# A change to a kernel

A Trainium2 kernel in raw Bass. Each change is traced through the code before it is run; then its result is given, and at the end why.

## The inputs

From the reference program:

~~~python
D_MODEL = 1024
BATCH = 1
SEQ = 512
DEPTH = 1
N_MEM = 256
D_MIX = D_MODEL
POOL_WIDTH = D_MIX // 2
POOL_WINDOWS = (2, 4, 8, 16)
POOL_GROUPS = len(POOL_WINDOWS)
POOL_GROUP_DIM = POOL_WIDTH // POOL_GROUPS
SGU_WIDTH = D_MIX - POOL_WIDTH
SGU_HEADS = 4
SGU_HEAD_DIM = SGU_WIDTH // SGU_HEADS
CHUNK = 128
D_IN_PROJ = POOL_WIDTH + 2 * SGU_WIDTH
XATTN_HEADS = 4
XATTN_HEAD_DIM = D_MODEL // XATTN_HEADS
D_FF = 2816
CONV_WIDTH = 3
EPS = 1e-6
ATTN_HEADS = 8
HEAD_DIM = 64
ATTN_WIDTH = ATTN_HEADS * HEAD_DIM
CONV_WIDTH_2 = D_MODEL - ATTN_WIDTH
CONV_KERNEL = 31
FFN_KERNEL = 3
BLOCK_Q = 128
IN_WIDTH = 3 * ATTN_WIDTH + 2 * CONV_WIDTH_2
_drawn_inputs = setup_inputs
def setup_inputs(seed=0):
    out = dict(first_inputs(seed))
    for name, value in second_inputs(seed + 1).items():
        if name != "x":
            out[name + "_2"] = value
    return out
def setup_inputs(seed=0):
    import zlib
    import numpy as np
    out = dict(_drawn_inputs(seed))
    spreads = {}
    factors = {'sgu_g': 3.735,
     'sgu_b': 2.856,
     'norm_xattn_g': 8.0,
     'mem_norm_g': 7.955,
     'conv_b': 4.377,
     'norm1_g_2': 5.606,
     'q_norm_g_2': 8.0,
     'k_norm_g_2': 8.0,
     'conv_dw_b_2': 8.0,
     'conv_ln_g_2': 24.484,
     'conv_ln_b_2': 47.431,
     'norm2_g_2': 5.4,
     'ffn_dw_b_2': 31.167,
     'norm_ffn_g': 3.893}
    for name, (base, spread) in spreads.items():
        noise = np.random.default_rng([zlib.crc32(name.encode()), seed]).standard_normal(out[name].shape)
        drawn = base * np.exp(spread * noise) if base else spread * noise
        out[name] = __import__('jax').numpy.asarray(drawn.astype(out[name].dtype))
    for name, factor in factors.items():
        out[name] = (out[name] * factor).astype(out[name].dtype)
    return out
~~~

## The kernel

This version passes the check below. Parts that the changes do not touch are left out, as marked.

~~~python
from contextlib import ExitStack
import concourse.bass as bass
import numpy as np
from concourse import mybir
F32 = mybir.dt.float32
F32R = mybir.dt.float32r
ACT = mybir.ActivationFunctionType
ALU = mybir.AluOpType
AX = mybir.AxisListType
P = 128
D = 1024
DT = D // P
SEQ = 512
ST = SEQ // P
MEM = 256
MT = MEM // P
FF = 2816
FT = FF // P
# ... lines 19 to 23 left out
HD = 64
TAPS = 31
# ... lines 26 to 28 left out
AUX = 4
# ... lines 30 to 42 left out
X_SCORES = (6, 4)
X_VALUES = 2
# ... lines 45 to 57 left out
QK = V2 + 4
# ... lines 59 to 61 left out
USE_LAG = 4
# ... lines 63 to 72 left out
NORM_MIX, NORM_MEM, NORM_XATTN, NORM_FFN, NORM_ONE, NORM_FINAL, NORM_TWO = range(7)
# ... lines 74 to 97 left out
def build(nc, a_mem, a_x, a_cols, a_mats, a_corr, a_w, a_out):
    ctx = ExitStack()
    with ctx:
        def sb(name, shape, dt=F32):
            return ctx.enter_context(nc.sbuf_tensor(name, shape, dt))
        def sem(name):
            return ctx.enter_context(nc.semaphore(name))
# ... lines 105 to 138 left out
        def x_value_part(half, hd, m, d):
            at = (hd % 2) * 2 * P + d * P
            return half[:, 4 + 2 * (hd // 2) + m, at:at + P]
# ... lines 142 to 145 left out
        q2 = units(0, 4).rearrange("p (m t) -> p m t", t=SEQ)
        k2 = units(4, 4).rearrange("p (m t) -> p m t", t=SEQ)
# ... lines 148 to 153 left out
        cols = sb("cols", [P, N_COLS])
        corr = sb("corr", [P, 4, PAD])
        gain_12 = sb("gain_12", [P, DT])
        square_12 = sb("square_12", [P, DT])
        ident = sb("ident", [P, P])
        ones = sb("ones", [P, 1])
        pair_ones = sb("pair_ones", [P, P])
        eps_q = sb("eps_q", [P, 1])
        eps_one = sb("eps_one", [P, 1])
        minus_half = sb("minus_half", [P, 8])
        mask_incl = sb("mask_incl", [P, P])
        far_below = sb("far_below", [P, P])
        ident_r = sb("ident_r", [P, P], F32R)
        far_below_r = sb("far_below_r", [P, P], F32R)
        neg_ones = sb("neg_ones", [P, P])
        with nc.sbuf_tensor("squares", [P, 5 * SEQ], F32) as squares:
            pass
        squares_r = sb("squares_r", [P, 5 * SEQ], F32R)
        k1_hi = squares_r[:, 0:4 * SEQ].rearrange("p (m t) -> p m t", t=MEM)
        k1_lo = rounded_units(0, 4).rearrange("p (m t) -> p m t", t=MEM)
        stick_last = squares[:, 2 * SEQ:2 * SEQ + STICK]
        sq = squares[:, 0:2 * SEQ].rearrange("p (a t) -> p a t", t=SEQ)
        ssq = squares[:, 2 * SEQ:4 * SEQ].rearrange("p (a t) -> p a t", t=SEQ)
# ... lines 177 to 182 stand in the diff
        tiny = sb("tiny", [P, 4, 8])
        top = sb("top", [P, XH, ST])
        rsum = sb("rsum", [P, XH, ST])
        ps = ctx.enter_context(nc.psum_tensor("ps", [P, 8, SEQ], F32))
        def col(name, k):
            return cols[:, bass.ds(COLS[name] + k, 1)]
        loaded_mem0, loaded_mem1 = sem("loaded_mem0"), sem("loaded_mem1")
        loaded_x = [sem(f"loaded_x{i}") for i in range(5)]
        loaded_first, first_hi, loaded_gains = sem("loaded_first"), sem("first_hi"), sem("loaded_gains")
        loaded_cols, loaded_mats = sem("loaded_cols"), sem("loaded_mats")
        w_loaded = [sem(f"w_loaded{s}") for s in range(RING)]
        w_hi_ready, w_lo_half, w_lo_ready = sem("w_hi_ready"), sem("w_lo_half"), sem("w_lo_ready")
        blocks_done, banks_freed = sem("blocks_done"), sem("banks_freed")
        consts0, consts, rounded, gain_ready = sem("consts0"), sem("consts"), sem("rounded"), sem("gain_ready")
        vstep = sem("vstep")
        tile_hi, tile_lo = sem("tile_hi"), sem("tile_lo")
        sq_ready, sq_added, sq_weighted = sem("sq_ready"), sem("sq_added"), sem("sq_weighted")
        summed, copied = sem("summed"), sem("copied")
        sums_ready, var_ready, rcol_ready = sem("sums_ready"), sem("var_ready"), sem("rcol_ready")
        spread_ready, spread_copied = sem("spread_ready"), sem("spread_copied")
        y_hi_ready, y_lo_ready = sem("y_hi_ready"), sem("y_lo_ready")
        v_scaled, v_gelu, v_var, v_rstd, v_shift, v_centred, vn_ready = (
            sem(n) for n in ("v_scaled", "v_gelu", "v_var", "v_rstd", "v_shift", "v_centred", "vn_ready"))
        u_gelu, pooled, pool_done, z_done, sgu_masked = (sem(n) for n in ("u_gelu", "pooled", "pool_done", "z_done", "sgu_masked"))
        sgu_bias_in, sgu_prod = sem("sgu_bias_in"), sem("sgu_prod")
        x_scores, x_top, x_exp, x_probs, x_turned, x_turned_hi, x_turned_lo, x_out, x_v_hi, x_v_lo = (
            sem(n) for n in ("x_scores", "x_top", "x_exp", "x_probs", "x_turned", "x_turned_hi", "x_turned_lo", "x_out", "x_v_hi",
                                 "x_v_lo"))
# ... lines 211 to 217 stand in the diff
            sem(n) for n in ("ln_sum", "ln_sums", "ln_xc", "ln_log", "ln_rstd", "ln_norm", "ln_silu"))
        v2_ready, v2_first, v2_shifted, v2_steps = (sem(n) for n in ("v2_ready", "v2_first", "v2_shifted", "v2_steps"))
        qk_square, ln_square, ln_added, ln_total_ready = (sem(n) for n in ("qk_square", "ln_square", "ln_added", "ln_total_ready"))
        final_done = sem("final_done")
        stored = sem("stored")
        TILES = ((0, 0, 512), (1, 0, 384), (2, 0, 256), (1, 384, 128))
        AT = (0, 512, 1024, 896)
        STICKS = 6
        SCANS = (3, 2, 0, 1)
        def stick_of(hd):
            n = hd % STICKS
# ... lines 229 to 234 stand in the diff
        VALUE_BANK = (6, 6, 6, 0)
        LN_BANK = 6
        OUT2_FIRST_BANK = 7
        ln_total = squares[:, 0:SEQ]
        CONV_BANK = (6, 7)
        mem_bc = final_bc[:, 0:MEM]
        def out_bank(first, m):
            return OUT2_FIRST_BANK if first + m == WOUT2 else m % RING
        def x_loaded(m):
            return loaded_x[m if m < 2 else 1 + m // 2]
# ... lines 245 to 249 left out
        def _(sp):
# ... lines 251 to 270 left out
            weights(((2 * RING, FFN1 + FFN_BLOCKS - DT, BLK), (FFN1 + FFN_BLOCKS - DT, GLU, FFN_CHUNKS[-1] * P),
                     (GLU, QK + RING, BLK)))
            for s in range(RING):
# ... lines 274 to 279 left out
                sp.wait_ge(w_lo_ready, QK + s + 1)
                sp.dma_start(w_raw[:, s, :], a_w[QK + RING + s]).then_inc(w_loaded[s], 16)
            weights(((WOUT2, BLOCKS - DT, BLK), (BLOCKS - DT, BLOCKS, FFN_CHUNKS[-1] * P)))
            last_down = ffn_plan(FFN2)[-1][3]
            for m in range(DT):
                sp.wait_ge(banks_freed, last_down + m + 1 - USE_LAG)
# ... lines 286 to 288 left out
        def _(pool):
# ... lines 290 to 294 left out
            def weights_lo_for(first, n):
                n = min(n, BLOCKS - RING - first)
                if n > 0:
                    with pool.Fori(0, n // RING) as i:
                        for s in range(RING):
                            pool.wait_ge(blocks_done, i * RING + (first + s + 1))
                            weights_lo(i * RING + (first + s + RING), s)
            def rstd(n, sizes=ST, at=0):
                pool.wait_ge(var_ready, n + 1)
                nc.gpsimd.tensor_tensor(rcol[:, n, 0:sizes], var[:, at:at + sizes], minus_half[:, 0:sizes],
                                        ALU.pow).then_inc(rcol_ready, 1)
            for t, value in ((ident, 0.0), (ones, 1.0), (pair_ones, 1.0), (minus_half, -0.5), (mask_incl, 1.0),
                             (far_below, 0.0), (neg_ones, -1.0),
                             (eps_q, HD * EPS), (eps_one, EPS)):
                nc.gpsimd.memset(t[:], value).then_inc(consts0, 1)
            pool.wait_ge(consts0, 9)
# ... lines 311 to 314 left out
            select(pair_ones[:, 0:HD], ALU.is_ge, 0.0, HD - 1, 0, -1)
            select(pair_ones[:, HD:P], ALU.is_ge, 0.0, -HD, 0, 1)
# ... lines 317 to 321 left out
            def weights_lo_next(b):
                pool.wait_ge(blocks_done, b + 1)
# ... lines 324 to 331 left out
            nc.gpsimd.tensor_tensor(tiny[:, 0, 0:ST], tiny[:, 1, 0:ST], minus_half[:, 0:ST], ALU.pow).then_inc(v_rstd, 1)
# ... lines 333 to 339 left out
            rstd(NORM_ONE)
            rstd(NORM_FINAL, at=ST)
            for b in range(GLU, V2 + 4):
                weights_lo_next(b)
                if b == GLU:
                    nc.gpsimd.memset(v2_before[0:1, 0, :], 0.0).then_inc(v2_first, 1)
                if b < V2 and (b - GLU) % 2 == 0:
                    i = (b - GLU) // 2
                    pool.wait_ge(glu_sig, i + 1)
                    nc.gpsimd.tensor_tensor(k2[:, i, :], k2[:, i, :], rstd_bc[:], ALU.mult).then_inc(glu_gate, 1)
                m = b - GLU - 3
                if m == 0:
# ... lines 352 to 358 stand in the diff
            for i in range(1, 4):
                pool.wait_ge(ln_sum, (2 if i == 1 else 4) * (TAPS - 1))
                if i > 1:
                    pool.wait_ge(ln_added, i - 1)
                nc.gpsimd.tensor_tensor(ln_total, conv[:, 0, :] if i == 1 else ln_total, conv[:, i, :],
                                        ALU.add).then_inc(ln_added if i < 3 else ln_total_ready, 1)
            weights_lo_for(WOUT2, FFN2 - WOUT2)
            rstd(NORM_TWO)
            weights_lo_for(FFN2, FFN_BLOCKS)
        @block.scalar
        def _(act):
            act.dma_start(cols[:, 0:GAINS], a_cols[:, 0:GAINS]).then_inc(loaded_gains, 16)
            def weights_hi(b, s, use):
                if b >= RING:
                    act.wait_ge(blocks_done, b + 1 - RING)
                act.wait_ge(w_loaded[s], 16 * (use + 1))
                nc.scalar.activation(w_hi[:, s, :], w_raw[:, s, :], ACT.Copy).then_inc(w_hi_ready, 1)
# ... lines 376 to 379 left out
            def weights_hi_loop(i, first, s):
                act.wait_ge(blocks_done, i * RING + (first + s + 1))
                act.wait_ge(w_loaded[s], i * 16 + 16 * (first // RING + 2))
                nc.scalar.activation(w_hi[:, s, :], w_raw[:, s, :], ACT.Copy).then_inc(w_hi_ready, 1)
# ... lines 384 to 389 left out
            def square(src, gain, n):
                if n >= 2:
                    act.wait_ge(sq_added, n - 1)
                nc.scalar.activation(sq[:, n % 2, 0:src.shape[1]], src, ACT.Square, scale=gain).then_inc(sq_ready, 1)
            def split_gain(dst, src, gain):
                nc.scalar.activation(dst, src, ACT.Copy, scale=gain).then_inc(tile_hi, 1)
            def residual(first, norm, gain):
                for m in range(DT):
                    new = ps[:, out_bank(first, m), :]
                    act.wait_ge(summed, R0[norm] + m + 1)
                    nc.scalar.activation(h[:, m, :], new, ACT.Copy).then_inc(copied, 1)
# ... lines 401 to 404 left out
            def ffn(first, both):
# ... lines 406 to 409 left out
                for first_b, n, pair0, down in ffn_plan(first):
                    with act.Fori(0, n // 2) as i:
                        for j in range(2):
                            s, pair = 2 * j, i * 2 + (pair0 + j)
                            for v in range(2 if both else 1):
                                act.wait_ge(f_scaled, pair * 2 + (s0 + v + 1))
                                nc.scalar.activation(acc[:, s + v, :], ps[:, s + v, :], ACT.Identity,
                                                     scale=col(w, pair + (2 * n_w + v * FT)),
                                                     bias=col(b, pair + v * FT)).then_inc(f_base, 1)
                            weights_hi_loop(i, first_b, s)
                            act.wait_ge(banks_freed, i * RING + (first_b + s + 1 - USE_LAG))
                            nc.scalar.activation(acc[:, s, :], acc[:, s, :], ACT.Silu).then_inc(f_silu, 1)
                            act.wait_ge(f_prod, pair + (f0 + 1))
                            nc.scalar.activation(y_hi[:, bass.ds(i * 2 + j, 1), :].rearrange("p a t -> p (a t)"),
                                                 prod[:, j, :], ACT.Copy).then_inc(y_hi_ready, 1)
# ... lines 425 to 433 left out
            nc.scalar.activation(w_hi[:, 0, 0:SEQ], w_raw[:, 0, 0:SEQ], ACT.Copy).then_inc(first_hi, 1)
# ... lines 435 to 437 left out
            nc.scalar.activation(w_hi[:, 0, SEQ:BLK], w_raw[:, 0, SEQ:BLK], ACT.Copy).then_inc(w_hi_ready, 1)
# ... lines 439 to 460 left out
            for b in range(4, INU[0]):
                weights_hi_for(b)
                if b == 6:
                    act.wait_ge(v_shift, 1)
                    for t in range(ST):
                        nc.scalar.activation(vtok[:, t, :], vtok[:, t, :], ACT.Identity, scale=tiny[:, 0, t:t + 1],
                                             bias=tiny[:, 2, t:t + 1]).then_inc(v_centred, 1)
            for t in range(4):
# ... lines 469 to 471 left out
                if t == 0:
                    for g in range(4):
                        act.wait_ge(pool_done, g + 1)
                        nc.scalar.activation(y_hi[:, g, :], ps[:, AUX + g, :], ACT.Copy,
                                             scale=col("pool_scale", g)).then_inc(y_hi_ready, 1)
# ... lines 477 to 480 left out
            for g in range(4):
                act.wait_ge(sgu_prod, g + 1)
                nc.scalar.activation(y_hi[:, 4 + g, :], u[:, g, :], ACT.Copy).then_inc(y_hi_ready, 1)
# ... lines 484 to 492 left out
            def x_values_hi(pair):
                act.wait_ge(blocks_done, WQ)
                for m in range(MT):
                    nc.scalar.activation(y_hi[:, 4 + 2 * pair + m, :], v1[:, m, pair * SEQ:(pair + 1) * SEQ],
                                         ACT.Copy).then_inc(x_v_hi, 1)
            def x_keys_hi():
                act.wait_ge(sums_ready, NORM_XATTN + 1)
                for n in range(4):
                    nc.scalar.activation(squares_r[:, n * SEQ:(n + 1) * SEQ], units(n, 1), ACT.Copy).then_inc(x_k_hi, 1)
            def x_query_hi(m):
                act.wait_ge(x_q_scaled, m + 1)
                nc.scalar.activation(q1_hi[:, m, :], ps[:, m if m < 4 else m % 2, :], ACT.Copy).then_inc(x_q_hi, 1)
            def x_turn_hi(hd):
                if hd % 2:
                    act.wait_ge(x_out, 2 * hd)
                for m in range(MT):
                    act.wait_ge(x_turned, 2 * hd + m + 1)
                    nc.scalar.activation(x_probs_t(0, hd, m), ps[:, X_VALUES + m, :], ACT.Copy).then_inc(x_turned_hi, 1)
            def x_result(hd):
                for d in range(2):
                    act.wait_ge(x_out, 2 * hd + (2 if hd % 2 else d + 1))
                    nc.scalar.activation(y_hi[:, 2 * hd + d, :], ps[:, X_VALUES + d, :], ACT.Copy).then_inc(y_hi_ready, 1)
# ... lines 515 to 539 left out
            residual(WO, NORM_FFN, lambda m: col("norm_ffn_g", m))
            ffn(FFN1, True)
            act.wait_ge(gain_ready, 2)
            residual(ffn_plan(FFN1)[-1][3], NORM_ONE, lambda m: gain_12[:, m:m + 1])
            nc.scalar.preload_act_table_set("sigmoid_and_others")
            for i in range(4):
                weights_hi_for(GLU + 2 * i)
                act.wait_ge(banks_freed, GLU + 2 * i + 1 - USE_LAG)
                nc.scalar.activation(k2[:, i, :], k2[:, i, :], ACT.Sigmoid).then_inc(glu_sig, 1)
                weights_hi_for(GLU + 2 * i + 1)
                act.wait_ge(banks_freed, GLU + 2 * i + 2 - USE_LAG)
                nc.scalar.activation(conv_acc(i), conv_in[:, i, :], ACT.Identity,
                                     scale=col("conv_dw_w_2", (TAPS - 1) * 4 + i),
                                     bias=col("conv_dw_b_2", i)).then_inc(conv_init, 1)
            for b in range(V2, QK):
                weights_hi_for(b)
            act.wait_ge(rcol_ready, NORM_ONE + 1)
            act.wait_ge(blocks_done, V2 + 4)
            for t in range(ST):
                nc.scalar.activation(v2[:, t, :], ps[:, t, :], ACT.Copy, scale=rcol[:, NORM_ONE, t:t + 1]).then_inc(v2_ready, 1)
            nc.scalar.preload_act_table_set("natural_log_exp_and_others")
            def s_parts_of(hd):
                act.wait_ge(s_z, hd + 1)
                if hd == 4:
# ... lines 564 to 580 stand in the diff
                nc.scalar.activation(conv[:, i, :], conv_acc(i), ACT.Copy).then_inc(conv_moved, 1)
            def qk_squares_of(t):
                act.wait_ge(banks_freed, QK + t + 1 - USE_LAG)
                if t >= 2:
                    act.wait_ge(qk_sums, t - 1)
                nc.scalar.activation(sq[:, t % 2, :], (q2, k2)[t % 2][:, t // 2, :], ACT.Square).then_inc(qk_square, 1)
            def s_weights(hd):
                act.wait_ge(s_turned, hd + 1)
                nc.scalar.activation(stick_of(hd), z_of(hd), ACT.Copy).then_inc(s_att, 1)
            def pair_values_hi(j):
                act.wait_ge(s_out, j + 1)
                nc.scalar.activation(y_hi[:, j, :], ps[:, VALUE_BANK[j], :], ACT.Copy).then_inc(y_hi_ready, 1)
            LOGS, SIGMOIDS = "natural_log_exp_and_others", "sigmoid_and_others"
            def ln_squares(first, n):
                for i in range(first, first + n):
# ... lines 596 to 631 stand in the diff
            weights_hi_for(QK + 5)
            qk_squares_of(6)
# ... lines 634 to 645 stand in the diff
            s_weights(6)
            ln_squares(0, 2)
            s_weights(7)
            ln_squares(2, 2)
            table(LOGS)
            pair_values_hi(3)
            act.wait_ge(ln_sums, 2)
            mean_square = ps[:, LN_BANK, :]
            nc.scalar.activation(mean_square, mean_square, ACT.Ln, scale=-1.0 / SEQ, bias=eps_one[:]).then_inc(ln_log, 1)
            act.wait_ge(ln_log, 1)
            nc.scalar.activation(mean_square, mean_square, ACT.Exp, scale=-0.5).then_inc(ln_rstd, 1)
            nc.scalar.preload_act_table_set("silu_and_others")
            for i in range(4):
                act.wait_ge(ln_norm, i + 1)
                nc.scalar.activation(conv[:, i, :], conv[:, i, :], ACT.Silu, scale=col("conv_ln_g_2", i),
                                     bias=col("conv_ln_b_2", i)).then_inc(ln_silu, 1)
                act.wait_ge(ln_silu, i + 1)
                nc.scalar.activation(y_hi[:, 4 + i, :], conv[:, i, :], ACT.Copy).then_inc(y_hi_ready, 1)
            residual(WOUT2, NORM_TWO, lambda m: col("norm2_g_2", m))
            ffn(FFN2, False)
        @block.vector
        def _(dve):
            own = Count()
            def multiply_by_rstd(out, b, bank, width=SEQ, by=rstd_bc):
                dve.wait_ge(blocks_done, b + 1)
                return nc.vector.tensor_tensor(out, ps[:, bank, 0:width], by[:, 0:width], ALU.mult)
            def add_squares(n, which, first, width=SEQ):
                dve.wait_ge(sq_ready, n + 1)
                dst = ssq[:, which, 0:width]
                if first:
                    nc.vector.tensor_copy(dst, sq[:, n % 2, 0:width]).then_inc(sq_added, 1)
                else:
                    dve.wait_ge(sq_added, n)
                    nc.vector.tensor_tensor(dst, dst, sq[:, n % 2, 0:width], ALU.add).then_inc(sq_added, 1)
            def add_squares_in_bank(n, bank, which, m, width=SEQ):
                dve.wait_ge(sq_ready, n + 1)
                total, square_in = ps[:, bank, 0:width], sq[:, n % 2, 0:width]
# ... lines 683 to 685 left out
                else:
                    dve.wait_ge(sq_added, n)
                    nc.vector.tensor_tensor(out, total, square_in, ALU.add).then_inc(sq_added, 1)
            def split_gain_lo(n, dst, src, gain, hi, done=tile_lo):
                dve.wait_ge(tile_hi, n + 1)
                nc.vector.scalar_tensor_tensor(out=dst, in0=src, scalar=gain, in1=hi.bitcast(F32), op0=ALU.mult,
                                               op1=ALU.subtract).then_inc(done, 1)
            def split_lo(dst, src, hi, n):
                dve.wait_ge(y_hi_ready, n + 1)
                nc.vector.tensor_tensor(dst, src, hi.bitcast(F32), ALU.subtract).then_inc(y_lo_ready, 1)
            def variance(n, count, sizes=ST):
                dve.wait_ge(sums_ready, n + 1 if n <= NORM_ONE else n)
                nc.vector.tensor_scalar(var[:, 0:sizes], ps[:, AUX, 0:sizes], 1.0 / count, EPS * EPS if n == NORM_ONE else EPS,
                                        ALU.mult, ALU.add).then_inc(var_ready, 1)
            def copy_spread(dst, n):
                dve.wait_ge(spread_ready, n + 1)
                nc.vector.tensor_copy(dst, ps[:, AUX + 1, 0:dst.shape[1]]).then_inc(spread_copied, 1)
# ... lines 703 to 705 left out
            def residual_squares(norm, m):
# ... lines 707 to 710 left out
                for kind in kinds:
# ... lines 712 to 714 left out
                    if m == 0:
                        nc.vector.tensor_scalar(out, square_in, weight, None, ALU.mult).then_inc(done, 1)
                    else:
                        dve.wait_ge(done, m if kind != kinds[-1] else n)
                        nc.vector.scalar_tensor_tensor(out=out, in0=square_in, scalar=weight, in1=total, op0=ALU.mult,
                                                       op1=ALU.add).then_inc(done, 1)
            def residual(first, norm, gain):
                for m in range(DT):
                    new = ps[:, out_bank(first, m), :]
                    dve.wait_ge(blocks_done, first + m + 1)
                    if norm == NORM_TWO:
                        nc.vector.scalar_tensor_tensor(out=new, in0=h[:, m, :], scalar=col("final_norm_g", m), in1=new,
                                                       op0=ALU.mult, op1=ALU.add).then_inc(summed, 1)
# ... lines 728 to 824 left out
            def pool_windows(g):
                dve.wait_ge(banks_freed, INP_FREED[g])
                src, step, at = pp[:, g, :], 1, 0
                while step < POOL_WINDOWS[g]:
                    dst = win[:, at, :]
# ... lines 830 to 832 left out
                    src, step, at = dst, 2 * step, 1 - at
# ... lines 834 to 931 left out
            def x_query(m):
                bank = m if m < 4 else m % 2
                multiply_by_rstd(ps[:, bank, :], WQ + m, bank).then_inc(x_q_scaled, 1)
            def x_query_lo(m):
                dve.wait_ge(x_q_hi, m + 1)
                nc.vector.tensor_tensor(q1_lo[:, m, :], ps[:, m if m < 4 else m % 2, :], q1_hi[:, m, :].bitcast(F32),
                                        ALU.subtract).then_inc(banks_freed, 1)
# ... lines 939 to 973 left out
            residual(WO, NORM_FFN, lambda m: col("norm_ffn_g", m))
# ... lines 975 to 977 left out
            residual(ffn_plan(FFN1)[-1][3], NORM_ONE, lambda m: gain_12[:, m:m + 1])
            variance(NORM_ONE, D)
            nc.vector.tensor_scalar(var[:, ST:2 * ST], ps[:, AUX, ST:2 * ST], 1.0 / D, EPS, ALU.mult, ALU.add).then_inc(var_ready, 1)
            spread(NORM_ONE)
# ... lines 982 to 987 left out
            def conv_taps(n):
                for _ in range(n):
# ... lines 990 to 994 left out
                    nc.vector.scalar_tensor_tensor(out=conv_acc(i)[:, j:], in0=conv_in[:, i, 0:SEQ - j],
                                                   scalar=col("conv_dw_w_2", (TAPS - 1 - j) * 4 + i),
                                                   in1=conv_acc(i)[:, j:], op0=ALU.mult, op1=ALU.add).then_inc(ln_sum, 1)
                    last_tap[i] = taps_done.tick()
            for i in range(4):
                bank = (2 * i + 1) % RING
                multiply_by_rstd(k2[:, i, :], GLU + 2 * i, (2 * i) % RING).then_inc(banks_freed, 1)
                if i == 1:
                    final_rstd()
                conv_taps((0, 4, 5, 5)[i])
                dve.wait_ge(blocks_done, GLU + 2 * i + 2)
# ... lines 1006 to 1026 stand in the diff
                    nc.vector.scalar_tensor_tensor(out=conv[:, i, :], in0=ps[:, LN_BANK, :], scalar=1.0 / SEQ, in1=conv[:, i, :],
                                                   op0=ALU.mult, op1=ALU.add).then_inc(ln_xc, 1)
            def ln_apply():
                dve.wait_ge(ln_rstd, 1)
                for i in range(4):
                    nc.vector.tensor_tensor(conv[:, i, :], ps[:, LN_BANK, :], conv[:, i, :], ALU.mult).then_inc(ln_norm, 1)
            def ln_square_total():
                for i in range(1, 4):
                    dve.wait_ge(ln_square, i + 1)
                    if i > 1:
                        dve.wait_ge(ln_added, i + 1)
                    nc.vector.tensor_tensor(ln_total, conv_in[:, 0, :] if i == 1 else ln_total, conv_in[:, i, :],
                                            ALU.add).then_inc(ln_added if i < 3 else ln_total_ready, 1)
            def value_steps():
                dve.wait_ge(v2_shifted, 48)
                for t in range(ST):
# ... lines 1043 to 1048 stand in the diff
            qk_input(0)
# ... lines 1050 to 1066 stand in the diff
            conv_taps(3)
# ... lines 1068 to 1076 stand in the diff
            qk_input(6)
# ... lines 1078 to 1085 stand in the diff
            s_scan(6)
            pair_values_lo(2)
            s_scan(7)
            ln_centre()
            ln_square_total()
            assert not tap_order
            pair_values_lo(3)
            ln_apply()
            for i in range(4):
                split_lo(y_lo[:, 4 + i, :], conv[:, i, :], y_hi[:, 4 + i, :], Y_MIX2 + 4 + i)
            dve.wait_ge(final_done, DT)
            residual(WOUT2, NORM_TWO, lambda m: col("norm2_g_2", m))
# ... lines 1098 to 1101 left out
            for m in range(DT):
                dve.wait_ge(blocks_done, down + m + 1)
                nc.vector.tensor_tensor(h[:, m, :], ps[:, m % RING, :], h[:, m, :], ALU.add).then_inc(banks_freed, 1)
        @block.tensor
        def _(pe):
# ... lines 1107 to 1110 left out
            def features(b, use, s, x, kt=8, width=SEQ, ready=None, bank=None, behind=RING, order=None,
                         begin=True, end=True, freed=0):
                bank = s if bank is None else bank
# ... lines 1114 to 1116 left out
                if freed:
                    pe.wait_ge(banks_freed, freed)
                elif begin and behind and (not isinstance(use, int) or use >= RING):
                    pe.wait_ge(banks_freed, use + 1 - behind)
                for n, k in enumerate(order):
# ... lines 1122 to 1125 left out
                    c = slice(k * P, (k + 1) * P)
                    mm = three(ps[:, bank, 0:width], (w_hi[:, s, c], w_lo[:, s, c]),
                               (x[0][:, k, 0:width], x[1][:, k, 0:width]), begin and n == 0, end and n == len(order) - 1)
                if end:
                    mm.then_inc(blocks_done, 1)
            def tokens_part(b, part, x, nt, bank0):
                s = b % RING
                for kk in range(2):
# ... lines 1134 to 1138 left out
                    for t in range(nt):
                        tok = slice(t * P, (t + 1) * P)
                        mm = three(ps[:, bank0 + t, :], (x[0][:, k, tok], x[1][:, k, tok]), (w_hi[:, s, c], w_lo[:, s, c]),
                                   k == 0, k == DT - 1)
                mm.then_inc(blocks_done, 1)
            def tokens(first, use, x, nt, bank0, ready=None):
                for s in range(4):
                    for kk in range(2):
# ... lines 1147 to 1151 left out
                        for t in range(nt):
                            tok = slice(t * P, (t + 1) * P)
                            out = ps[:, bank0 + t, :]
                            if k == 0:
                                pe.wait_ge(banks_freed, use + 1 - RING + t)
                            pe.matmul(out, x[0][:, k, tok], w_hi[:, s, c], start=k == 0, stop=False)
                            pe.matmul(out, x[1][:, k, tok], w_hi[:, s, c], start=False, stop=False)
                            mm = pe.matmul(out, x[0][:, k, tok], w_lo[:, s, c], start=False, stop=k == DT - 1)
                    mm.then_inc(blocks_done, 1)
            def square_sums(added, sizes=ST, which=(0,)):
                pe.wait_ge(sq_added, added)
                for i, w in enumerate(which):
                    for t in range(sizes):
                        mm = pe.matmul(ps[:, AUX, i * ST + t:i * ST + t + 1], ssq[:, w, t * P:(t + 1) * P], ones[:],
                                       start=True, stop=True)
                mm.then_inc(sums_ready, 1)
            def spread_rstd(n, sizes=ST):
# ... lines 1169 to 1171 left out
                for t in range(sizes):
                    mm = pe.transpose(ps[:, AUX + 1, t * P:(t + 1) * P], rcol[:, n, t:t + 1].broadcast_to([P, P]), ident[:])
# ... lines 1174 to 1224 left out
            for hd in range(4):
                pe.wait_ge(y_lo_ready, Y_MIX + hd + 1)
                for c in range(ST):
                    mm = pe.matmul(ps[:, AUX + hd, c * P:(c + 1) * P], vtok[:, c, hd * P:(hd + 1) * P], sgu_w[:, hd, :],
# ... lines 1229 to 1244 left out
            def x_scores_of(hd):
# ... lines 1246 to 1250 left out
                for t in range(ST):
                    for d in range(2):
                        tok, m = slice(t * P, (t + 1) * P), 2 * hd + d
                        mm = three(ps[:, X_SCORES[hd % 2] + t // 2, (t % 2) * MEM:(t % 2 + 1) * MEM],
# ... lines 1255 to 1257 left out
            def x_turn(hd):
# ... lines 1259 to 1263 left out
                for m in range(MT):
                    for t in range(ST):
                        mm = pe.transpose(ps[:, X_VALUES + m, t * P:(t + 1) * P], probs[:, hd % 2, t, m * P:(m + 1) * P], ident[:])
                    mm.then_inc(x_turned, 1)
            def x_values(hd):
# ... lines 1269 to 1271 left out
                for d in range(2):
                    for m in range(MT):
                        mm = three(ps[:, X_VALUES + d, :], (x_value_part(y_hi, hd, m, d), x_value_part(y_lo, hd, m, d)),
                                   (x_probs_t(0, hd, m), x_probs_t(1, hd, m)), m == 0, m == MT - 1)
                    mm.then_inc(x_out, 1)
# ... lines 1277 to 1312 left out
            for m in range(2, DT):
                features(WO + m, WO + m - USE_LAG, m % RING, yy)
            def ffn(first, norm, y0, before):
                for first_b, n, pair0, down in ffn_plan(first):
                    start = 0
                    if pair0 == 0:
                        start = 1
                        for s in range(RING):
                            features(first_b + s, first_b + s - USE_LAG, s, xg, ready=residual_ready(before) if s == 0 else None)
# ... lines 1322 to 1325 left out
                    with pe.Fori(start, n // 2) as i:
                        for s in range(RING):
                            features(i * RING + (first_b + s), i * RING + (first_b + s - USE_LAG), s, xg)
                    for ks in (range(n - 2), range(n - 2, n)):
                        for s in range(3):
                            features(down + s, down + s - USE_LAG, s, yy, ready=y_ready(y0 + pair0), order=ks,
                                     begin=ks[0] == 0, end=ks[0] != 0)
                    for s in range(3, RING):
                        features(down + s, down + s - USE_LAG, s, yy, kt=n)
                    with pe.Fori(1, DT // RING) as i:
                        for s in range(RING):
                            features(i * RING + (down + s), i * RING + (down + s - USE_LAG), s, yy, kt=n)
            ffn(FFN1, NORM_FFN, Y_F1, WO)
            features(GLU, GLU - USE_LAG, 0, xg, ready=residual_ready(ffn_plan(FFN1)[-1][3]))
            square_sums(SQ0[NORM_ONE] + 8, which=(0, 1))
            features(GLU + 1, GLU + 1 - USE_LAG, 1, xg)
            spread_rstd(NORM_ONE)
            features(GLU + 2, GLU + 2 - USE_LAG, 2, xg)
            spread_rstd(NORM_FINAL)
            for b in range(GLU + 3, V2):
                features(b, b - USE_LAG, b % RING, xg)
# ... lines 1347 to 1353 stand in the diff
                        pe.wait_ge(banks_freed, V2 - USE_LAG)
                    elif t < 4:
                        pe.wait_ge(conv_moved, 2)
# ... lines 1357 to 1369 stand in the diff
                for t in (3, 2, 0, 1):
                    bank, at, n = TILES[ST - 1 - t]
                    for hd in heads:
                        r = slice(HD * (hd % 2), HD * (hd % 2) + HD)
                        pe.matmul(ps[:, 3 * (hd % 2) + bank, at:at + n], q2[r, j, t * P:(t + 1) * P],
                                  k2[r, j, 0:n], start=t != 0, stop=False, skip_group_check=True)
                for hd in heads:
                    bank = 3 * (hd % 2)
                    pe.matmul(ps[:, bank, 3 * P:], ident_r[:], far_below_r[:], start=False, stop=False, skip_group_check=True)
                    pe.matmul(ps[:, bank + 1, 2 * P:].rearrange("p (a t) -> p a t", t=P), ident_r[:],
                              far_below_r[:].rearrange("p (a t) -> p a t", a=1).broadcast_to([P, 2, P]), start=False, stop=False,
                              skip_group_check=True)
                    pe.matmul(ps[:, bank + 2, P:2 * P], ident_r[:], far_below_r[:], start=False, stop=False,
                              skip_group_check=True).then_inc(s_z, 1)
            def s_turn(hd):
                def turn(t, key):
                    bank, at, _ = TILES[ST - 1 - t]
                    src = bank * SEQ + at + key * P
                    to = AT[key] + (t - key) * P
                    return pe.transpose(z_of(hd)[:, to:to + P], stick_of(hd)[:, src:src + P], ident[:])
# ... lines 1390 to 1396 left out
                turn(3, 1)
                turn(3, 3)
                pe.wait_ge(s_summed, ST * hd + 4)
                turn(1, 0)
                turn(1, 1)
                turn(2, 2)
                mm = turn(3, 2)
                mm.then_inc(s_turned, 1)
            def pair_values(j):
# ... lines 1406 to 1412 stand in the diff
                    for hd in (2 * j, 2 * j + 1):
                        r = slice(HD * (hd % 2), HD * (hd % 2) + HD)
                        pe.wait_ge(s_att, hd + 1)
                        mm = pe.matmul(ps[r, VALUE_BANK[j], tile * P:], v2[:, tile, hd * HD:(hd + 1) * HD],
                                       stick_of(hd)[:, AT[tile]:AT[tile] + TILES[tile][2]], start=tile == 0, stop=tile == ST - 1,
                                       skip_group_check=True)
                mm.then_inc(s_out, 1)
            def ln_channel_sums(n):
                pe.wait_ge(ln_total_ready, n + 1)
                pe.wait_ge(*((y_lo_ready, Y_MIX2 + 3), (ln_xc, 4))[n])
                pe.matmul(ps[:, LN_BANK, :], neg_ones[:], ln_total, start=True, stop=True).then_inc(ln_sums, 1)
            def output2(m, ks, begin=False, end=False):
                features(WOUT2 + m, WOUT2 + m - USE_LAG, m % RING, yy, ready=y_ready(Y_MIX2), order=ks, begin=begin, end=end,
                         bank=out_bank(WOUT2, m))
# ... lines 1427 to 1518 left out
    for at, blocks in ((INV, _token_blocks(w_in[:, 1024:1536])), (INP, _feature_blocks(w_in[:, 0:512])),
                       (MEMK, _feature_blocks(g["wk"])), (INU, _feature_blocks(w_in[:, 512:1024])),
                       (MEMV[0], _token_blocks(g["wv"][:, 0:512])), (MEMV[1], _token_blocks(g["wv"][:, 512:1024]))):
# ... lines 1522 to 1545 left out
~~~

## The check

Each version is built for the chip and then run in the instruction-level simulator with its race detector on. The run must end, and the outputs must be finite and agree with the reference within bounds. A version can fail by a data race, a semaphore race, a deadlock, NaN or inf, wrong values, a read of memory that it has not written, or a refusal by the build. The simulator fills memory that was never written with NaN and refuses most reads of bytes that still belong to an earlier tile. The race detector takes semaphore waits and drains, with what follows from them, as order. Queue order serves between TensorE's matmuls and transposes, except in the row-tile case below; on another engine it does not order a compute instruction's write after an earlier compute instruction's read, whatever the distance. It also counts as data races, when nothing orders them, two engines on one PSUM bank and 32-partition quadrant, reads included; two matmuls from different row tiles of one tiling mode into one bank and quadrant; and two Pool instructions in which different Q7 cores both read or both write the same 16 partitions, the cores being counted from each operand's start partition. A wait on an engine's compute instruction covers its earlier compute instructions. Most reads of SBUF or PSUM bytes last written under another tensor's name are refused, padding included.

## Change 1, to the kernel above

~~~diff
--- before.py
+++ after.py
@@ -177,6 +177,8 @@
         rstd_bc = sb("rstd_bc", [P, SEQ])
         final_bc = sb("final_bc", [P, SEQ])
         var = sb("var", [P, 8])
+        q_var, key_gain = sb("q_var", [P, ST]), sb("key_gain", [P, 1])
+        q_total, q_scale, q_minus = (sb(n, [P, 4, 2 * ST]) for n in ("q_total", "q_scale", "q_minus"))
         rcol = sb("rcol", [P, 8, ST])
         bn = sb("bn", [P, ST, 6])
         bna = sb("bna", [P, ST, 2])
@@ -211,7 +213,8 @@
         x_k_hi, x_k_lo, x_q_scaled, x_q_hi = (sem(n) for n in ("x_k_hi", "x_k_lo", "x_q_scaled", "x_q_hi"))
         f_scaled, f_base, f_silu, f_prod = (sem(n) for n in ("f_scaled", "f_base", "f_silu", "f_prod"))
         glu_sig, glu_gate, conv_init, conv_moved = sem("glu_sig"), sem("glu_gate"), sem("conv_init"), sem("conv_moved")
-        qk_sums, qk_log, qk_rstd, qk_ready = (sem(n) for n in ("qk_sums", "qk_log", "qk_rstd", "qk_ready"))
+        qk_sums, k_log, k_rstd, k_ready = (sem(n) for n in ("qk_sums", "k_log", "k_rstd", "k_ready"))
+        q_setup, q_totals, q_scaled, q_negated = (sem(n) for n in ("q_setup", "q_totals", "q_scaled", "q_negated"))
         s_z, s_parts, s_summed, s_turned, s_att, s_out = (
             sem(n) for n in ("s_z", "s_parts", "s_summed", "s_turned", "s_att", "s_out"))
         ln_sum, ln_sums, ln_xc, ln_log, ln_rstd, ln_norm, ln_silu = (
@@ -229,6 +232,9 @@
             return stick_slab[:, n, :] if n < 3 else stick_last if n == 3 else y_free[:, n - 4, 4 * SEQ:4 * SEQ + STICK]
         def backwards(ap):
             return bass.AP(ap.tensor, ap.offset + ap.shape[1] - 1, [ap.ap[0], (-1, ap.shape[1])])
+        def tile_at(t):
+            bank, at, n = TILES[ST - 1 - t]
+            return slice(bank * SEQ + at, bank * SEQ + at + n)
         def z_of(hd):
             return ps[:, 3 * (hd % 2):3 * (hd % 2) + 3, :].rearrange("p a t -> p (a t)")[:, 0:STICK]
         QK_BANK = (4, 5, 6, 7, 6, 7, 6, 7)
@@ -352,7 +358,12 @@
                     pool.wait_ge(spread_copied, NORM_FINAL + 1)
                 if 0 <= m < DT:
                     nc.gpsimd.tensor_tensor(h[:, m, :], h[:, m, :], final_bc[:], ALU.mult).then_inc(final_done, 1)
+            def q_rstd(j):
+                pool.wait_ge(q_totals, j + 1)
+                nc.gpsimd.tensor_tensor(q_scale[:, j, :], q_total[:, j, :], minus_half[:], ALU.pow).then_inc(q_scaled, 1)
             for b in range(QK, WOUT2):
+                if b in (QK, QK + 1, QK + 3, QK + 6):
+                    q_rstd((QK, QK + 1, QK + 3, QK + 6).index(b))
                 weights_lo_next(b)
             pool.wait_ge(conv_moved, 2)
             pool.wait_ge(qk_sums, 8)
@@ -564,17 +575,25 @@
                     act.wait_ge(v2_steps, ST)
                 if hd >= STICKS:
                     act.wait_ge(s_out, (hd - STICKS) // 2 + 1)
-                nc.scalar.activation(stick_of(hd), z_of(hd), ACT.Sigmoid, scale=-1.0).then_inc(s_parts, 1)
-                nc.scalar.activation(z_of(hd), z_of(hd), ACT.Sigmoid).then_inc(s_parts, 1)
+                act.wait_ge(q_scaled, hd // 2 + 1)
+                act.wait_ge(q_negated, hd // 2 + 1)
+                for t in SCANS:
+                    c, scale = tile_at(t), slice(2 * t + hd % 2, 2 * t + hd % 2 + 1)
+                    nc.scalar.activation(stick_of(hd)[:, c], z_of(hd)[:, c], ACT.Sigmoid,
+                                         scale=q_minus[:, hd // 2, scale]).then_inc(s_parts, 1)
+                    nc.scalar.activation(z_of(hd)[:, c], z_of(hd)[:, c], ACT.Sigmoid,
+                                         scale=q_scale[:, hd // 2, scale]).then_inc(s_parts, 1)
+            def q_negate(j):
+                act.wait_ge(q_scaled, j + 1)
+                nc.scalar.activation(q_minus[:, j, :], q_scale[:, j, :], ACT.Copy, scale=-1.0).then_inc(q_negated, 1)
             def table(name):
                 nc.scalar.preload_act_table_set(name)
-            def qk_rstd_of(t):
-                r = ps[:, QK_BANK[t], :]
-                act.wait_ge(qk_sums, t + 1)
-                nc.scalar.activation(r, r, ACT.Ln, scale=1.0 if t % 2 == 0 else 1.0 / HD,
-                                     bias=(eps_q, eps_one)[t % 2][:]).then_inc(qk_log, 1)
-                act.wait_ge(qk_log, t + 1)
-                nc.scalar.activation(r, r, ACT.Exp, scale=-0.5).then_inc(qk_rstd, 1)
+            def k_rstd_of(j):
+                r = ps[:, QK_BANK[2 * j + 1], :]
+                act.wait_ge(qk_sums, 2 * j + 2)
+                nc.scalar.activation(r, r, ACT.Ln, scale=1.0 / HD, bias=eps_one[:]).then_inc(k_log, 1)
+                act.wait_ge(k_log, j + 1)
+                nc.scalar.activation(r, r, ACT.Exp, scale=-0.5).then_inc(k_rstd, 1)
             act.wait_ge(consts0, 9)
             act.wait_ge(ln_sum, 2 * (TAPS - 1))
             for i in range(2):
@@ -596,36 +615,36 @@
                     act.wait_ge(ln_xc, i + 1)
                     nc.scalar.activation(conv_in[:, i, :], conv[:, i, :], ACT.Square).then_inc(ln_square, 1)
             qk_squares_of(0)
-            qk_rstd_of(0)
             qk_squares_of(1)
             weights_hi_for(QK)
-            qk_rstd_of(1)
+            k_rstd_of(0)
             qk_squares_of(2)
             table(SIGMOIDS)
+            q_negate(0)
             s_parts_of(0)
             s_parts_of(1)
             table(LOGS)
-            qk_rstd_of(2)
             weights_hi_for(QK + 1)
             s_weights(0)
             qk_squares_of(3)
-            qk_rstd_of(3)
+            k_rstd_of(1)
             s_weights(1)
             weights_hi_for(QK + 2)
             table(SIGMOIDS)
             qk_squares_of(4)
+            q_negate(1)
             s_parts_of(2)
             s_parts_of(3)
             table(LOGS)
             weights_hi_for(QK + 3)
-            qk_rstd_of(4)
             qk_squares_of(5)
             weights_hi_for(QK + 4)
             s_weights(2)
-            qk_rstd_of(5)
+            k_rstd_of(2)
             s_weights(3)
             pair_values_hi(0)
             table(SIGMOIDS)
+            q_negate(2)
             s_parts_of(4)
             s_parts_of(5)
             table(LOGS)
@@ -634,12 +653,12 @@
             weights_hi_for(QK + 6)
             weights_hi_for(QK + 7)
             qk_squares_of(7)
-            qk_rstd_of(6)
-            qk_rstd_of(7)
+            k_rstd_of(3)
             s_weights(4)
             s_weights(5)
             table(SIGMOIDS)
             pair_values_hi(1)
+            q_negate(3)
             s_parts_of(6)
             s_parts_of(7)
             pair_values_hi(2)
@@ -1006,21 +1025,30 @@
                 dve.wait_ge(glu_gate, i + 1)
                 nc.vector.tensor_tensor(conv_in[:, i, :], ps[:, bank, :], k2[:, i, :], ALU.mult).then_inc(banks_freed, 1)
                 conv_taps((3, 5, 5, 42)[i])
-            def qk_apply(t):
-                dst = (q2, k2)[t % 2][:, t // 2, :]
-                dve.wait_ge(qk_rstd, t + 1)
-                nc.vector.scalar_tensor_tensor(out=dst, in0=dst, scalar=col(("q_norm_g_2", "k_norm_g_2")[t % 2], 0),
-                                               in1=ps[:, QK_BANK[t], :], op0=ALU.mult, op1=ALU.mult).then_inc(qk_ready, 1)
+            def k_apply(j):
+                dst = k2[:, j, :]
+                dve.wait_ge(k_rstd, j + 1)
+                nc.vector.scalar_tensor_tensor(out=dst, in0=dst, scalar=key_gain[:], in1=ps[:, QK_BANK[2 * j + 1], :],
+                                               op0=ALU.mult, op1=ALU.mult).then_inc(k_ready, 1)
+            def q_sum(j):
+                dve.wait_ge(qk_sums, 2 * j + 1)
+                nc.vector.tensor_tensor(q_total[:, j, :].rearrange("p (t h) -> p t h", h=2),
+                                        ps[:, QK_BANK[2 * j], 0:2 * ST].rearrange("p (t h) -> p t h", h=2),
+                                        q_var[:].rearrange("p (t h) -> p t h", h=1).broadcast_to([P, ST, 2]),
+                                        ALU.add).then_inc(q_totals, 1)
             def s_scan(hd):
-                dve.wait_ge(s_parts, 2 * hd + 2)
-                for t in SCANS:
-                    bank, at, n = TILES[ST - 1 - t]
-                    c = slice(bank * SEQ + at, bank * SEQ + at + n)
+                for n, t in enumerate(SCANS):
+                    dve.wait_ge(s_parts, 2 * ST * hd + (2, 6, 6, 8)[n])
+                    c = tile_at(t)
                     stick = backwards(stick_of(hd)[:, c])
                     nc.vector.tensor_tensor_scan(stick, stick, backwards(z_of(hd)[:, c]), 0.0, ALU.mult,
                                                  ALU.add).then_inc(s_summed, 1)
             def qk_input(t):
-                multiply_by_rstd((q2, k2)[t % 2][:, t // 2, :], QK + t, QK_BANK[t]).then_inc(banks_freed, 1)
+                if t % 2:
+                    multiply_by_rstd(k2[:, t // 2, :], QK + t, QK_BANK[t]).then_inc(banks_freed, 1)
+                else:
+                    dve.wait_ge(blocks_done, QK + t + 1)
+                    nc.vector.tensor_copy(q2[:, t // 2, :], ps[:, QK_BANK[t], :]).then_inc(banks_freed, 1)
             def ln_centre():
                 dve.wait_ge(ln_sums, 1)
                 for i in range(4):
@@ -1043,6 +1071,11 @@
                     nc.vector.tensor_tensor(v2[:, t, :], v2[:, t, :], v2_before[:, t, :], ALU.subtract).then_inc(v2_steps, 1)
             def pair_values_lo(j):
                 split_lo(y_lo[:, j, :], ps[:, VALUE_BANK[j], :], y_hi[:, j, :], Y_MIX2 + j)
+            dve.wait_ge(consts0, 9)
+            dve.wait_ge(var_ready, NORM_ONE + 1)
+            nc.vector.tensor_scalar(q_var[:], var[:, 0:ST], eps_q[:], None, ALU.mult).then_inc(q_setup, 1)
+            nc.vector.tensor_tensor(key_gain[:], col("q_norm_g_2", 0), col("k_norm_g_2", 0), ALU.mult).then_inc(q_setup, 1)
+            dve.wait_ge(q_setup, 2)
             dve.wait_ge(v2_ready, ST)
             for t in range(ST):
                 nc.vector.memset(tiny[:, 3, t:t + 1], 0.0).then_inc(banks_freed, 1)
@@ -1050,17 +1083,17 @@
             conv_taps(5)
             qk_input(1)
             conv_taps(3)
-            qk_apply(0)
-            qk_apply(1)
+            q_sum(0)
+            k_apply(0)
             conv_taps(1)
             qk_input(2)
             conv_taps(9)
             s_scan(0)
-            qk_apply(2)
+            q_sum(1)
             qk_input(3)
             s_scan(1)
             conv_taps(5)
-            qk_apply(3)
+            k_apply(1)
             conv_taps(1)
             qk_input(4)
             value_steps()
@@ -1068,9 +1101,9 @@
             s_scan(2)
             qk_input(5)
             s_scan(3)
-            qk_apply(4)
+            q_sum(2)
             conv_taps(1)
-            qk_apply(5)
+            k_apply(2)
             conv_taps(3)
             pair_values_lo(0)
             conv_taps(11)
@@ -1078,8 +1111,8 @@
             s_scan(4)
             qk_input(7)
             s_scan(5)
-            qk_apply(6)
-            qk_apply(7)
+            q_sum(3)
+            k_apply(3)
             conv_taps(5)
             pair_values_lo(1)
             conv_taps(len(tap_order))
@@ -1347,7 +1380,13 @@
             tokens(V2, V2 - USE_LAG, xg, ST, 0)
             def qk_sum(t):
                 pe.wait_ge(qk_square, t + 1)
-                pe.matmul(ps[:, QK_BANK[t], :], pair_ones[:], sq[:, t % 2, :], start=True, stop=True).then_inc(qk_sums, 1)
+                if t % 2:
+                    mm = pe.matmul(ps[:, QK_BANK[t], :], pair_ones[:], sq[:, 1, :], start=True, stop=True)
+                else:
+                    for n in range(ST):
+                        mm = pe.matmul(ps[:, QK_BANK[t], 2 * n:2 * n + 2], sq[:, 0, n * P:(n + 1) * P], pair_ones[:, 0:P:HD],
+                                       start=True, stop=True)
+                mm.then_inc(qk_sums, 1)
             def qk_block(t, ks=range(DT)):
                 if ks[0] == 0:
                     if t < 2:
@@ -1357,13 +1396,14 @@
                     elif t == 6:
                         pe.wait_ge(y_lo_ready, Y_MIX2 + 1)
                     else:
-                        pe.wait_ge(qk_ready, t - 1)
+                        pe.wait_ge(*{4: (q_totals, 2), 5: (k_ready, 2), 7: (k_ready, 3)}[t])
                 features(QK + t, 0, t % RING, xg, bank=QK_BANK[t], behind=0, order=ks, begin=ks[0] == 0, end=ks[-1] == DT - 1)
             def pair_scores(j):
                 heads = (2 * j, 2 * j + 1)
-                pe.wait_ge(qk_ready, 2 * j + 2)
+                pe.wait_ge(banks_freed, QK + 2 * j + 1 - USE_LAG)
+                pe.wait_ge(k_ready, j + 1)
                 if j == 0:
-                    pe.wait_ge(banks_freed, QK - USE_LAG)
+                    pe.wait_ge(q_totals, 1)
                     pe.wait_ge(rounded, 2)
                 if j >= 1:
                     pe.wait_ge(s_att, 2 * j)
@@ -1406,7 +1446,7 @@
                 if j == 0:
                     pe.wait_ge(v2_steps, ST)
                 if j < 2:
-                    pe.wait_ge(qk_ready, 5 + 2 * j)
+                    pe.wait_ge(q_totals, 3 + j)
                 if j == 2:
                     pe.wait_ge(y_lo_ready, Y_MIX2 + 2)
                 for tile in range(ST):
~~~

### Trace

1. Hunks in order.
- Buffers added: `q_var` [P,4], `key_gain` [P,1], and `q_total`, `q_scale`, `q_minus` [P,4,8] each.
- Semaphores: `qk_log/qk_rstd/qk_ready` become `k_log/k_rstd/k_ready`; `q_setup`, `q_totals`, `q_scaled`, `q_negated` are new.
- Helper `tile_at`.
- Pool: `q_rstd(j)` inside the QK loop.
- ACT: `s_parts_of` goes per tile with pointer scales, `q_negate` is added, and Ln/Exp remain for keys only.
- DVE: `k_apply`, `q_sum`, finer `s_scan` waits, a plain q copy, and a setup block.
- PE: the even `qk_sum` writes [token,2] columns, and the waits of `qk_block`, `pair_scores` and `pair_values` change.

2. Algebra. The old query was q·r·(Σq²r²+HD·EPS)^-0.5. The new one is q·(Σq²+HD·EPS/r²)^-0.5. `rcol` is `var`^-0.5, so 1/r² is `var[:,0:ST]`, and `q_var = var*eps_q` with eps_q = HD*EPS. These agree. Both norm gains act on the same head dimension, so their product may sit on the key. Key squares are taken before `k_apply`, as they should be.

3. Layout of sums. Even t has lhsT `sq[:,0,n*P:(n+1)*P]` and rhs `pair_ones[:,0:P:HD]`, which is columns 0 and 64. The two selects keep partitions 0..63 for columns below 64 and 64..127 for the rest. The output is [token, 2n+head], 8 columns in total. `q_sum` views it as (t h) and adds `q_var` broadcast over h. `s_parts_of` takes scale column 2*t+hd%2, and partitions of z tile t are query tokens of tile t. This matches. Four `start=True` matmuls in one bank clear bits, but none accumulates, so values stay.

4. Operand legality. `q_sum` has one PSUM input. Pool touches only SBUF: `q_total`, `minus_half` [P,8], `q_scale`, eight columns each. ACT's scale is a [P,1] fp32 pointer. All fit.

5. First writers. `q_var` and `key_gain` are covered by `dve.wait_ge(q_setup, 2)`. `var` is written at `var_ready` 5, which is waited for, and `eps_q` by `consts0` 9. `q_total[j]` → `q_totals` j+1 → Pool. `q_scale[j]` → `q_scaled` → ACT, waited for in both functions. `q_minus` → `q_negated`. NORM_TWO's later write of `var` comes after the `q_setup` wait that closes the read.

6. Does a scan now collide with ACT in PSUM? SCANS = (3,2,0,1). Tile 3 is bank 0, tile 2 is bank 1 columns 0..383, tile 0 is bank 1 columns 384..511, tile 1 is bank 2 (plus 3 for odd heads). Waits for hd=0 are 2, 6, 6, 8; for hd=7 they are 58, 62, 62, 64. At 2, ACT has left bank 0. At 6, both tiles of bank 1 are finished. At 8 all are. DVE and ACT never share a bank; a wait of 4 for tile 2 would have.

7. Can `s_turn` overtake ACT, given that scans no longer wait for the whole head? Its early waits are left out. Early turns are (0,0), (2,0), (3,0) into bank 0 and (2,1), (3,1), (3,3) into bank 1. The printed `s_summed` +4 precedes (2,2), (3,2) into bank 2. Any turn needs a scan of its source. Sources of (3,0), (2,0), (0,0) imply `s_parts` at least 2, and ACT is then out of bank 0. Bank 1 writes must already follow DVE's two scans there (+3), which implies 6. The finer counts suffice.

8. ACT in place: the second sigmoid overwrites the z tile that the first read. Both stream the identical tile with the same pattern, and the second reads those bytes itself. The dependency has the whole-head form's shape, merely cut in four, so no new pair of accesses is made.

9. Bank reuse in PE. Banks by t are 4,5,6,7,6,7,6,7.
- t=4 (bank 6) waits `q_totals` 2, whose `q_sum(1)` read bank 6.
- t=5 (bank 7) waits `k_ready` 2.
- t=6 waits `y_lo_ready` Y_MIX2+1.
- t=7 waits `k_ready` 3.
- `pair_values(0)` (bank 6) waits `q_totals` 3, and `pair_values(1)` waits 4.
- `pair_scores(0)` overwrites banks 0..5; `q_totals` 1 covers bank 4, `k_ready` 1 covers bank 5, and `banks_freed` QK-3 exceeds the removed QK-4.

For bank 7 in `output2(0)`, `pair_scores(3)`'s `k_ready` 4 replaces `qk_ready` 8, if PE still issues it earlier; that sequence is left out.

10. Is q2 complete for scores? `banks_freed` ≥ QK+2j-3 means `qk_input(2j)` has finished: QK-3 for j=0, QK+3 for j=3. No later pass writes q2, so nothing races with ACT's square or the scores. k2's in-place `k_apply` waits `k_rstd`, which follows `qk_sums`, which follows ACT's square.

11. Deadlock through Pool. `weights_lo_next(b)` supplies block b+4.
- `q_rstd(0)` precedes QK's and needs blocks QK and QK+1, whose parts came from QK-4 and QK-3.
- `q_rstd(1)` holds up weights QK+5; `q_sum(1)` needs block QK+2 and `s_scan(0)`, which needs only `q_scaled` 1.
- `q_rstd(2)` holds up QK+7; `q_sum(2)` stands behind `qk_input(5)`, whose weights came at b=QK+1, and `s_scan(3)`, which needs `q_scaled` 2.
- `q_rstd(3)` holds up WOUT2+2; `q_sum(3)` stands behind `qk_input(7)` (weights from b=QK+3) and `s_scan(5)` (`q_scaled` 3).

The ACT halves for b=QK+4 and QK+5 precede `q_negate(3)`. No cycle is visible.

12. ACT against DVE. `qk_squares_of(2)` needs `qk_input(2)`, after `k_apply(0)`, after `k_rstd_of(0)`, which is earlier on ACT. `qk_squares_of(4)` needs `k_apply(1)`, fed by `k_rstd_of(1)`, also earlier. `q_negate(2)` needs `q_sum(2)`, behind `s_scan(3)`, fed by the earlier `s_parts_of(3)`. For `sq`, the `qk_sums` t-1 wait still guards the slot, and each even sum increments once, on its last matmul.

13. Mask. `far_below_r` is added to scores now unscaled, then multiplied by `q_scale`. Is it deep enough against raw queries? Its value is in left-out lines. A modest fill could leak weight; a very large one could not. This is the one numeric point the print does not close.

14. Weighing. Counts, banks and layout all close. The riskiest new access is DVE's scan beside ACT's sigmoids, closed by `(2, 6, 6, 8)[n]`. The remaining doubts are the mask's depth and the unprinted PE order. The forecast is a pass.

Verdict before the run: it passes the check (chance of passing: 80 in 100).

### Result

The version passed the check.

## Why change 1 passed

A near version failed with a data race:

~~~text
PsumBankConflict: PSUM bank conflict (core 0): DVE READ(ps) and the earlier Activation WRITE(ps) both use PSUM bank 1, partitions 0-31, and nothing orders them: the earlier instruction is Activation instruction #426 and engine DVE is only synchronized with Activation instructions through #424.
Prior Instruction I-1814 : ACT Activation out=[dt.float32@ps_set+896:[[4096, 128], [1, 128]]] in=[dt.float32@ps_set+896:[[4096, 128], [1, 128]], 0, dt.float32@q_scale_set:[[32, 128], [1, 1]], 0] func=ActivationFunctionType.Sigmoid  update:S[s_parts]++1
[cut]
~~~

From that version to this one:

~~~diff
--- before.py
+++ after.py
@@ -1039,5 +1039,5 @@
             def s_scan(hd):
                 for n, t in enumerate(SCANS):
-                    dve.wait_ge(s_parts, 2 * ST * hd + 2 * n + 2)
+                    dve.wait_ge(s_parts, 2 * ST * hd + (2, 6, 6, 8)[n])
                     c = tile_at(t)
                     stick = backwards(stick_of(hd)[:, c])
~~~

`s_parts_of` now runs tile by tile in the order of `SCANS` (3, 2, 0, 1), with two `s_parts` increments per tile, while `s_scan` starts before the head is complete. For an even head, tile 3 fills PSUM bank 0, tile 2 is bank 1 columns 0 to 383, tile 0 is bank 1 columns 384 to 511, and tile 1 is in bank 2. The scan of tile 2 therefore touches other bytes than the sigmoids of tile 0, but the same bank.

The line `dve.wait_ge(s_parts, 2 * ST * hd + (2, 6, 6, 8)[n])` makes that scan wait for 6, when both tiles of bank 1 are finished. The near version's `2 * n + 2` waits for only 4. Its message names an ACT write at `ps_set+896`, which is 512 + 384: tile 0 in bank 1. DVE is synchronized only through #424 and the write is #426, two instructions later, as a wait short by two would leave it.

The message states the deciding rule: two engines on one bank and the same partitions with nothing ordering them. The Trainium skill's PSUM page says the same of the chip, disjoint columns included. The new query scale also holds: `q_var` carries the epsilon term in the variance's units, and `q_scaled` and `q_negated` guard both operands.

The trace in hindsight. The forecast was right. Step 6 decided it: it mapped the tiles to banks, recounted the waits as 2, 6, 6, 8 for head 0 and 58, 62, 62, 64 for head 7, and said that 4 for tile 2 would collide, which is the near version's fault. Step 7 rested on left-out early waits and turns of `s_turn`, step 9 on PE's unprinted order, and step 13 on the unprinted value of `far_below_r`. Step 8 closed the in-place sigmoid partly by likeness to the earlier form. The pass settles these doubts for the simulator and the test's inputs only; a chip run is not run.

To carry over. When a producer on one engine is cut into tiles so that another engine can start early in PSUM, set each wait by the last producer tile in the same bank and quadrant, not by the last one on the same columns.
